# A change to a kernel

A Trainium2 kernel in raw Bass. Each change is traced through the code before it is run; then its result is given, and at the end why.

## The inputs

From the reference program:

~~~python
D_MODEL = 2048
BATCH = 1
SEQ = 256
DEPTH = 2
N_MIXERS = 2
N_RET_LAYERS = (DEPTH + 1) // 2
N_NSA_LAYERS = DEPTH // 2
EPS = 1e-6
NEG_INF = -1e30
FORCE_SCORE = 1e4
RET_HEADS = 8
RET_DK = D_MODEL // RET_HEADS
RET_DV = 2 * RET_DK
RET_QK_W = RET_HEADS * RET_DK
RET_V_W = RET_HEADS * RET_DV
RET_IN = 2 * RET_QK_W + 2 * RET_V_W
RET_CHUNK = 128
NSA_HEADS = 16
NSA_GROUPS = 4
NSA_REP = NSA_HEADS // NSA_GROUPS
NSA_DH = D_MODEL // NSA_HEADS
NSA_WIDTH = NSA_HEADS * NSA_DH
NSA_KV = NSA_GROUPS * NSA_DH
NSA_BRANCHES = 3
NSA_IN = NSA_WIDTH + 6 * NSA_KV + NSA_HEADS * NSA_BRANCHES + NSA_WIDTH
CMP_LEN = 32
CMP_STRIDE = 16
SLC_BLOCK = 64
TOP_N = 16
WINDOW = 512
Q_BLOCK = 128
kernel_name = "interleaved_retention_nsa_gated_hybrid"
_drawn_inputs = setup_inputs
def setup_inputs(seed: int = 0) -> dict:
    key = jax.random.key(seed)
    ks = jax.random.split(key, 14)
    nrm = lambda k, shape, scale: jax.random.normal(k, shape, jnp.float32) * scale
    return {
        "x": nrm(ks[0], (BATCH, SEQ, D_MODEL), 1.0),
        "norm_g": 1.0 + nrm(ks[1], (DEPTH, D_MODEL), 0.01),
        "ret_w_in": nrm(ks[2], (N_RET_LAYERS, D_MODEL, RET_IN), D_MODEL ** -0.5),
        "ret_w_out": nrm(ks[3], (N_RET_LAYERS, RET_V_W, D_MODEL), RET_V_W ** -0.5),
        "nsa_w_in": nrm(ks[4], (N_NSA_LAYERS, D_MODEL, NSA_IN), D_MODEL ** -0.5),
        "nsa_cmp_pos_k": nrm(ks[5], (N_NSA_LAYERS, CMP_LEN, NSA_DH), 0.1),
        "nsa_cmp_w1_k": nrm(ks[6], (N_NSA_LAYERS, CMP_LEN * NSA_DH, NSA_DH), (CMP_LEN * NSA_DH) ** -0.5),
        "nsa_cmp_w2_k": nrm(ks[7], (N_NSA_LAYERS, NSA_DH, NSA_DH), NSA_DH ** -0.5),
        "nsa_cmp_pos_v": nrm(ks[8], (N_NSA_LAYERS, CMP_LEN, NSA_DH), 0.1),
        "nsa_cmp_w1_v": nrm(ks[9], (N_NSA_LAYERS, CMP_LEN * NSA_DH, NSA_DH), (CMP_LEN * NSA_DH) ** -0.5),
        "nsa_cmp_w2_v": nrm(ks[10], (N_NSA_LAYERS, NSA_DH, NSA_DH), NSA_DH ** -0.5),
        "nsa_w_out": nrm(ks[11], (N_NSA_LAYERS, NSA_WIDTH, D_MODEL), NSA_WIDTH ** -0.5),
        "final_g": 1.0 + nrm(ks[12], (D_MODEL,), 0.01),
    }
def setup_inputs(seed=0):
    import zlib
    import numpy as np
    out = dict(_drawn_inputs(seed))
    spreads = {}
    factors = {'norm_g': 4.853, 'nsa_cmp_pos_k': 8.0, 'nsa_cmp_pos_v': 3.87, 'final_g': 5.806}
    for name, (base, spread) in spreads.items():
        noise = np.random.default_rng([zlib.crc32(name.encode()), seed]).standard_normal(out[name].shape)
        drawn = base * np.exp(spread * noise) if base else spread * noise
        out[name] = __import__('jax').numpy.asarray(drawn.astype(out[name].dtype))
    for name, factor in factors.items():
        out[name] = (out[name] * factor).astype(out[name].dtype)
    return out
~~~

## The kernel

This version passes the check below. Parts that the changes do not touch are left out, as marked.

~~~python
from contextlib import ExitStack
import concourse.bass as bass
from concourse import mybir
F32 = mybir.dt.float32
F32R = mybir.dt.float32r
ACT = mybir.ActivationFunctionType
ALU = mybir.AluOpType
AX = mybir.AxisListType
P = 128
EPS = 1e-6
COLS = 512
KPC = 4
RING = 4
BRANCHES = 3
CMP_LEN, CMP_STRIDE = 32, 16
RET_HEADS = 8
NSA_HEADS = 16
def known(n, value):
    return type(n) is int and n == value
def trunk(nc, x, norm_g, ret_w_in, ret_w_out, nsa_w_in, cmp_pos_k, cmp_w1_k, cmp_w2_k, cmp_pos_v,
          cmp_w1_v, cmp_w2_v, nsa_w_out, final_g, identity, decay, neg_slopes, distance,
          cmp_seen, out):
    _, S, D = x.shape
    TT = S // P
    KT = D // P
    H = RET_HEADS
    DK = D // H
    G = NSA_HEADS // 4
    R = NSA_HEADS // G
    DH = D // NSA_HEADS
    KV = G * DH
    NC = (S - CMP_LEN) // CMP_STRIDE + 1
    NG = NSA_HEADS * BRANCHES
    GATE_COL = D + 6 * KV
    Z_COL = GATE_COL + NG
    CG = D // COLS
# ... lines 37 to 46 left out
    with ExitStack() as ctx:
        def sb(name, shape, dt=F32):
            return ctx.enter_context(nc.sbuf_tensor(name, shape, dt))
        def sem(name):
            return ctx.enter_context(nc.semaphore(name))
        w_raw = sb("w_raw", [P, RING, KPC, COLS])
        w_hi = sb("w_hi", [P, RING, KPC, COLS], F32R)
        w_lo = sb("w_lo", [P, RING, KPC, COLS], F32R)
        hT = sb("hT", [P, KT, 2, S], F32R)
        yT_hi = sb("yT_hi", [P, KPC, S], F32R)
# ... lines 57 to 63 stand in the diff
        vw = sb("vw", [P, TT, KV])
# ... lines 65 to 68 left out
        cols = sb("cols", [P, 96])
        gates = sb("gates", [P, TT, NG])
# ... lines 71 to 73 left out
        rstd = sb("rstd", [P, 3, TT])
# ... lines 75 to 81 left out
        factor = sb("factor", [P, TT, BRANCHES])
# ... lines 83 to 88 stand in the diff
            for d in dims:
                n *= d
            v = arena[:, at:at + n]
            if len(dims) == 2:
                v = v.rearrange("p (a b) -> p a b", a=dims[0])
# ... lines 94 to 106 stand in the diff
        vw_row = vw[:, :, :].rearrange("p t n -> p (t n)")
        gate_w = vw_row[:, 0:KT * NG].rearrange("p (k n) -> p k n", k=KT)
# ... lines 109 to 112 left out
        silu_zT = piece(4096, R, S)
        y32 = silu_zT
        qhT = piece(5120, R, S)
# ... lines 116 to 119 left out
        final_gain = piece(0, D)
        gained = w_raw[:, :, 0:TT, :]
# ... lines 122 to 127 stand in the diff
        chunk_done = sem("chunk_done")
        acc_free = [sem("acc_free0"), sem("acc_free1")]
        x_in = [sem(f"x_in{j}") for j in range(CG)]
        ident_in, norm_g_in, pos_in, decays_in = sem("ident_in"), sem("norm_g_in"), sem("pos_in"), sem("decays_in")
        alibi_in = sem("alibi_in")
        w1_in, w2_in, gain_in = sem("w1_in"), sem("w2_in"), sem("gain_in")
        stored = sem("stored")
        cols_psum, cols_ready = sem("cols_psum"), sem("cols_ready")
# ... lines 136 to 143 stand in the diff
        yT_psum, yT_hi_done, yT_done = sem("yT_psum"), sem("yT_hi_done"), sem("yT_done")
        rstd_row_psum, rstd_row_ready = sem("rstd_row_psum"), sem("rstd_row_ready")
        window_ready, hid_psum, hid_ready, cmp_psum, cmp_ready = sem("window_ready"), sem("hid_psum"), sem("hid_ready"), sem("cmp_psum"), sem("cmp_ready")
# ... lines 147 to 150 left out
        pT_psum, pT_ready, v_now_ready, pv_psum = sem("pT_psum"), sem("pT_ready"), sem("v_now_ready"), sem("pv_psum")
        zT_ready = sem("zT_ready")
        y32_done, nsa_hi_done, nsa_yT_done = sem("y32_done"), sem("nsa_hi_done"), sem("nsa_yT_done")
# ... lines 154 to 201 stand in the diff
            def chunk(q, s, halves):
                if not known(q, 0):
                    sp.wait_ge(lo_done, 4 * q + s - 3)
                for to, src in halves:
                    sp.dma_start(to, src).then_inc(raw_in[s], 16)
# ... lines 207 to 254 left out
        def _(pool):
            pool.dma_start(stage[0:CMP_LEN, 1, 0:P], cmp_pos_k[0]).then_inc(pos_in, 16)
# ... lines 257 to 263 stand in the diff
            pool.wait_ge(const_made, 1)
            def token_factor(n, tiles, step):
                pool.wait_ge(meansq_done, step + 1)
# ... lines 267 to 303 left out
        def _(act):
# ... lines 305 to 337 left out
            for i in range(2):
                act.copy(w_hi[:, 0, 2 * i:2 * i + 2, :], w_raw[:, 0, 2 * i:2 * i + 2, :]).then_inc((first_hi, hi_done)[i], 1)
            norm_high(0, 1)
# ... lines 341 to 346 stand in the diff
                for i in range(2):
                    act.copy(to[:, 2 * i:2 * i + 2, :], side[2 + i][:, :].rearrange("p (a b) -> p a b", a=2)).then_inc(yT_hi_done, 1)
            def retention(h):
                first = known(h, 0)
                q = ret_q(h)
                n0 = 4 * q
                for c in range(12 if first else RET_C):
                    ahead(q, c)
                    if first and c < 2:
# ... lines 356 to 377 stand in the diff
                        ins.then_inc(y_ready, 1)
                    if c == 0 and not first:
# ... lines 380 to 404 left out
            for c in range(4 * KV_GROUPS):
# ... lines 406 to 408 left out
                if c == 3:
# ... lines 410 to 415 stand in the diff
                    n = 0 if c == 6 else 1
# ... lines 417 to 421 left out
                if c == 16:
                    act.wait_ge(w1_in, 32)
                    act.copy(yT_hi[:, 0:3, :].rearrange("p a b -> p (a b)"), gate_w.rearrange("p a b -> p (a b)")).then_inc(gw_hi, 1)
# ... lines 425 to 432 stand in the diff
                act.wait_ge(pT_psum, R * g + r + 1)
                for b in range(2):
                    act.copy(pT[:, b, :, r * P:(r + 1) * P], side[b][:, 0:3 * P].rearrange("p (a b) -> p a b", a=3))
# ... lines 436 to 442 stand in the diff
                    act.wait_ge(*out_projected(g))
# ... lines 444 to 447 left out
            def sparse(g):
                q = nsa_q(g)
                kinds = nsa_chunks(g)
# ... lines 451 to 462 stand in the diff
            sparse(0)
            with act.Fori(1, G - 1) as g:
# ... lines 465 to 480 left out
        def _(dve):
# ... lines 482 to 494 left out
            def mean_square(n):
                dve.wait_ge(squares_done, CG * n + CG)
                if n:
                    dve.wait_ge(rstd_done, n)
                dve.tensor_reduce(meansq[:, :], sumsq[:, :, :], AX.X, ALU.add).then_inc(meansq_done, 1)
            def add_residual(chunk, pair, j):
# ... lines 501 to 521 stand in the diff
            norm_low(0, 0)
            for i in range(2):
                dve.wait_ge((first_hi, hi_done)[i], 1)
                half = slice(2 * i, 2 * i + 2)
                dve.tensor_tensor(w_lo[:, 0, half, :], w_raw[:, 0, half, :], w_hi[:, 0, half, :].bitcast(F32), ALU.subtract).then_inc((first_lo, lo_done)[i], 1)
            norm_low(0, 1)
            low(0, 1)
            dve.wait_ge(cols_psum, 2)
            dve.tensor_copy(cols[:, 2 * KT:96], acc[1][1][:, 0:2 * CMP_LEN]).then_inc(cols_ready, 1)
            def head_stats(h):
                dve.wait_ge(o_psum, h + 1)
                for t in range(TT):
                    dve.bn_stats(bn6[:, t, :], side[t][:, :]).then_inc(stats_done, 1)
                dve.wait_ge(stats_done, TT * h + TT)
                if known(h, 0):
                    dve.wait_ge(table_loaded, 1)
                    dve.wait_ge(rstd_done, 1)
                dve.tensor_scalar(eps[:, :], meansq[:, :], EPS, None, ALU.mult)
# ... lines 540 to 546 stand in the diff
                                                   op0=ALU.subtract, op1=ALU.mult)
                ins.then_inc(side_read, 1)
            def low_yT(h):
                hi, lo = last_head_yT if known(h, H - 1) else (yT_hi, yT_lo)
# ... lines 551 to 555 left out
            def retention(h):
                first = known(h, 0)
                q = ret_q(h)
                for c in range(12 if first else RET_C):
                    ahead(q, c)
                    if first and c < 2:
                        norm_low(0, 2 + c)
# ... lines 563 to 570 stand in the diff
                            dve.wait_ge(decays_in, 16)
                            dve.wait_ge(rstd_done, 1)
                        mask = decays[:, bass.ds(h, 1), :].rearrange("p a b -> p (a b)")
# ... lines 574 to 584 stand in the diff
                        low_yT(h - 1)
                    if c == 14 and known(h, H - 1):
                        low_yT(h)
            retention(0)
            with dve.Fori(1, H - 1) as h:
                retention(h)
# ... lines 591 to 601 stand in the diff
                    dve.wait_ge(hid_psum, n)
# ... lines 603 to 635 left out
                ins.then_inc(prob_ready, 1)
# ... lines 637 to 643 stand in the diff
                if c == 1:
                    mean_square(1)
                if c in (3, 7, 11, 19, 23):
                    if c == 3:
                        dve.wait_ge(rstd_row_ready, 1)
                    if c == 7:
# ... lines 650 to 661 stand in the diff
                                      yT_hi[:, 0:3, :].rearrange("p a b -> p (a b)").bitcast(F32), ALU.subtract).then_inc(gw_done, 1)
                if c == 25:
                    dve.wait_ge(gatesT_psum, 1)
                    dve.tensor_copy(gatesT, acc[0][0][0:NG, 0:S]).then_inc(gatesT_ready, 1)
                if c == FIRST_SCORES:
# ... lines 667 to 673 stand in the diff
                    head_probs(0, 0)
# ... lines 675 to 680 left out
            def low_y(g):
                hi, lo = group_yT(g)
# ... lines 683 to 686 left out
            def sparse(g):
                q = nsa_q(g)
                kinds = nsa_chunks(g)
                at = SLOTS[len(kinds)]
                for c, kind in enumerate(kinds):
# ... lines 692 to 696 left out
                    if c == at["values"]:
                        combine(g)
# ... lines 699 to 709 stand in the diff
                        head_scores(g + 1, 0)
# ... lines 711 to 731 left out
            for t in range(TT):
# ... lines 733 to 742 left out
                dve.tensor_reduce(meansq[:, t:t + 1], sumsq[:, t:t + 1, :], AX.X, ALU.add).then_inc(meansq_done, 1)
                dve.wait_ge(rstd_done, 3 + t)
                at = gained[:, 0:2, t, :]
# ... lines 746 to 800 stand in the diff
                else:
# ... lines 802 to 804 left out
                for i in range(KPC):
                    k = KPC * j + i
                    for t in range(TT):
                        at = (i % 2) * S + t * P
# ... lines 809 to 822 left out
            pe.transpose(acc[1][1][:, 0:2 * CMP_LEN], stage[0:2 * CMP_LEN, 1, 0:P], ident[0:2 * CMP_LEN, 0:2 * CMP_LEN]).then_inc(cols_psum, 1)
# ... lines 824 to 841 stand in the diff
                            pe.wait_ge(hT_done, CG)
                        for i in range(2):
                            pe.matmul(side[2][:, 0:2 * P], kT[:, i, 0:P], qT[:, i, :], start=(i == 0), stop=(i == 1))
                        for i in range(2):
                            ins = pe.matmul(side[2][:, 2 * P:3 * P], kT[:, i, P:2 * P], qT[:, i, P:2 * P], start=(i == 0), stop=(i == 1))
# ... lines 847 to 867 stand in the diff
                pe.wait_ge(y_ready, h + 1)
                transpose_tiles(y_sb, (2, 3)).then_inc(yT_psum, 1)
            retention(0)
            with pe.Fori(1, H - 1) as h:
# ... lines 872 to 882 stand in the diff
                u = R * g + r
                if not known(u, 0):
                    pe.wait_ge(score_read, u)
# ... lines 886 to 895 stand in the diff
                    for t, (a, z) in enumerate(FULL):
                        ins = pe.matmul(side[2 + b][:, a - extra:z], qhT[:, r, t * P:(t + 1) * P], keys[:, 0:z - a + extra], start=True, stop=True)
                ins.then_inc(score_psum, 1)
            for c in range(4 * KV_GROUPS):
# ... lines 900 to 906 stand in the diff
                    pe.wait_ge(rstd_done, 2)
                    pe.wait_ge(hT_done, 2 * CG - 1)
# ... lines 909 to 918 left out
                if c in (6, 10):
# ... lines 920 to 924 left out
                    else:
                        pe.wait_ge(cmp_ready, 1)
                        for g in range(G):
                            ins = pe.matmul(side[3][0:NC, g * DH:(g + 1) * DH], hidden[:, g * NC:(g + 1) * NC], w2[:, :], start=True, stop=True)
# ... lines 929 to 935 stand in the diff
                        w = slice(k * NG, k * NG + P)
# ... lines 937 to 947 left out
                    head_scores(0, 0)
# ... lines 949 to 955 stand in the diff
                        pe.transpose(side[b][:, i * P:(i + 1) * P], prob[:, b, at:at + P], ident[:, :])
                    ins = pe.transpose(side[b][0:NC, 3 * P:4 * P], prob[:, 0, CMP_AT[b]:CMP_AT[b] + NC], ident[:, :])
                ins.then_inc(pT_psum, 1)
            def weighted_values(g):
# ... lines 960 to 962 left out
                for t, tiles in enumerate((((0, 0),), ((1, 0), (2, 1)))):
                    first = True
# ... lines 965 to 970 left out
            def sparse(g):
                q = nsa_q(g)
                u0, u1 = nsa_uses(g)
                kinds = nsa_chunks(g)
                at = SLOTS[len(kinds)]
                last = "q" not in kinds
# ... lines 977 to 991 stand in the diff
                        head_scores(g, at["scores"].index(c) + 1)
# ... lines 993 to 995 left out
# ... lines 996 to 1004 stand in the diff
def shape_constants(S, NC):
# ... lines 1006 to 1036 left out
    S = given["x"].shape[1]
# ... lines 1038 to 1045 left out
~~~

## The check

Each version is built for the chip and then run in the instruction-level simulator with its race detector on. The run must end, and the outputs must be finite and agree with the reference within bounds. A version can fail by a data race, a semaphore race, a deadlock, NaN or inf, wrong values, a read of memory that it has not written, or a refusal by the build. The simulator fills memory that was never written with NaN and refuses most reads of bytes that still belong to an earlier tile. The race detector takes semaphore waits and drains, with what follows from them, as order. Queue order serves between TensorE's matmuls and transposes, except in the row-tile case below; on another engine it does not order a compute instruction's write after an earlier compute instruction's read, whatever the distance. It also counts as data races, when nothing orders them, two engines on one PSUM bank and 32-partition quadrant, reads included; two matmuls from different row tiles of one tiling mode into one bank and quadrant; and two Pool instructions in which different Q7 cores both read or both write the same 16 partitions, the cores being counted from each operand's start partition. A wait on an engine's compute instruction covers its earlier compute instructions. Most reads of SBUF or PSUM bytes last written under another tensor's name are refused, padding included.

## Change 1, to the kernel above

~~~diff
--- before.py
+++ after.py
@@ -57,7 +57,9 @@
         yT_lo = sb("yT_lo", [P, KPC, S], F32R)
         res = sb("res", [P, TT, D])
         stage = sb("stage", [P, TT, COLS])
-        rstd_row = stage[:, 0, 0:S]
+        stage_row = stage[:, :, :].rearrange("p t n -> p (t n)")
+        rstd_row = stage_row[:, 3 * S:4 * S]
+        low_part = [stage_row[:, i * S:(i + 1) * S] for i in range(3)]
         ksT = sb("ksT", [P, G, NC + S])
         kwT = sb("kwT", [P, G, S])
         vs = sb("vs", [P, TT, KV])
@@ -83,6 +85,19 @@
         hT_hi, hT_lo = hT[:, :, 0, :], hT[:, :, 1, :]
         last_head_yT = hT_hi[:, KT - KPC:KT, :], hT_lo[:, KT - KPC:KT, :]
         last_group_yT = hT_hi[:, 0:KPC, :], hT_lo[:, 0:KPC, :]
+        with ExitStack() as first_layer:
+            def early(name, shape, dt=F32):
+                return first_layer.enter_context(nc.sbuf_tensor(name, shape, dt))
+            decays = early("decays", [P, H, 2 * P])
+            v_hi = early("v_hi", [P, TT, COLS], F32R)
+            v_lo = early("v_lo", [P, TT, COLS], F32R)
+            silu_gate = early("silu_gate", [P, TT, COLS])
+            qT = early("qT", [P, 2, S])
+            kT = early("kT", [P, 2, S])
+            sT = early("sT", [P, 3 * P])
+            sT_hi = early("sT_hi", [P, 3 * P], F32R)
+            sT_lo = early("sT_lo", [P, 3 * P], F32R)
+        y_sb = silu_gate
         arena = sb("arena", [P, 7616])
         def piece(at, *dims):
             n = 1
@@ -94,13 +109,6 @@
             if len(dims) == 3:
                 v = v.rearrange("p (a b c) -> p a b c", a=dims[0], b=dims[1])
             return v
-        decays = piece(0, H, 2 * P)
-        v_sb = piece(2048, TT, COLS)
-        silu_gate = piece(3072, TT, COLS)
-        y_sb = piece(4096, TT, COLS)
-        qT = piece(5120, 2, S)
-        kT = piece(5632, 2, S)
-        sT = piece(6144, 3 * P)
         w1 = piece(0, CMP_LEN, DH)
         rawT = piece(4096, G, S)
         window = piece(5120, CMP_LEN, G * NC)
@@ -122,6 +130,7 @@
         pair_banks = [[ctx.enter_context(nc.psum_tensor(f"acc{a}{t}", [P, COLS], F32)) for t in range(TT)] for a in range(2)]
         side = [ctx.enter_context(nc.psum_tensor(f"side{i}", [P, COLS], F32)) for i in range(4)]
         acc = pair_banks + [side[0:2]]
+        parts = [pair_banks[m // 2][m % 2] for m in range(4)]
         raw_in = [sem(f"raw_in{s}") for s in range(RING)]
         hi_done, lo_done = sem("hi_done"), sem("lo_done")
         first_hi, first_lo = sem("first_hi"), sem("first_lo")
@@ -136,8 +145,10 @@
         hT_psum, hT_hi_done, hT_done = sem("hT_psum"), sem("hT_hi_done"), sem("hT_done")
         squares_done, meansq_done, rstd_step, rstd_done = sem("squares_done"), sem("meansq_done"), sem("rstd_step"), sem("rstd_done")
         const_made, table_loaded = sem("const_made"), sem("table_loaded")
-        qT_ready = sem("qT_ready")
-        sT_psum, sT_ready, o_psum = sem("sT_psum"), sem("sT_ready"), sem("o_psum")
+        part_done, low_copied, scaled = sem("part_done"), sem("low_copied"), sem("scaled")
+        v_taken = sem("v_taken")
+        sT_psum, sT_masked, sT_hi_done, sT_ready, o_psum = sem("sT_psum"), sem("sT_masked"), sem("sT_hi_done"), sem("sT_ready"), sem("o_psum")
+        v_hi_done = sem("v_hi_done")
         stats_done, mv_done, head_rstd_step, head_rstd_done = sem("stats_done"), sem("mv_done"), sem("head_rstd_step"), sem("head_rstd_done")
         side_read = sem("side_read")
         y_ready = sem("y_ready")
@@ -154,48 +165,40 @@
         last_tile0, last_added = sem("last_tile0"), sem("last_added")
         gained_done, final_dve, final_act = sem("gained_done"), sem("final_dve"), sem("final_act")
         RET_C = 16
-        RET_OUT_PAIR = (1, 0, 1, 2)
         def ret_q(h):
             return 4 * h - 1 if not known(h, 0) else 0
         RET_TAIL_Q = 4 * H - 1
         KV_Q = RET_TAIL_Q + 1
         KV_COLS = [D + i * KV for i in range(4)] + [0, D + 4 * KV, D + 5 * KV]
         KV_GROUPS = len(KV_COLS)
-        def kv_taken(i):
-            pair = (i + 1) % 2
-            return acc_free[pair], KV_USES[pair] + i // 2 + 1
-        def q_taken(g):
-            return (acc_free[0], nsa_uses(g)[0] + 1)
-        def z_taken(g):
-            return (acc_free[1], nsa_uses(g)[1] + 1)
         def nsa_q(g):
             return KV_Q + KV_GROUPS + 3 * g - (0 if known(g, 0) else 1)
         NSA_TAIL_Q = nsa_q(G - 1) + 2
         def nsa_chunks(g):
             return ["z"] * 4 + ([] if known(g, G - 1) else ["q"] * 4) + ([] if known(g, 0) else ["out"] * 4)
+        def bank_free(pair, bank, uses):
+            return acc_free[pair], 2 * uses - 1 + bank
         def ret_uses(h):
-            return (3 * h - 1, 3 * h - 2) if not known(h, 0) else (0, 0)
-        RET_TAIL_USES = (3 * H - 1, 3 * H - 2)
-        def side_reads(h):
-            return 2 * h - 1
-        KV_USES = (RET_TAIL_USES[0] + 2, RET_TAIL_USES[1] + 2)
-        NSA_USES = (KV_USES[0] + 4, KV_USES[1] + 4)
+            return 4 * h - 2 if not known(h, 0) else 0
+        RET_TAIL_USES = 4 * H - 2
+        KV_T = {0: 0, 1: 1, 2: 2, 4: 3, 5: 4}
+        KV_USES = RET_TAIL_USES + 2
+        NSA_USES = (KV_USES + len(KV_T) + 1, KV_USES + len(KV_T))
         def nsa_uses(g):
-            first = known(g, 0)
-            return tuple(u if first else u + 3 * g - 2 for u in NSA_USES)
+            return tuple(u if known(g, 0) else u + 4 * g - 2 for u in NSA_USES)
+        def z_at(g):
+            return H + len(KV_T) + 2 * g
         SLOTS = {12: dict(scores=(1, 3, 5), factors=(2, 4, 6), probsT=(1, 3, 5, 7), values=8, next=10, next_factors=11),
                  8: dict(scores=(0, 2, 4), factors=(1, 3, 5), probsT=(0, 2, 4, 6), values=7, next=7, next_factors=8)}
         FIRST_SCORES = 4 * KV_GROUPS - 3
-        NSA_TAIL_USES = (nsa_uses(G - 1)[0] + 2, nsa_uses(G - 1)[1] + 3)
-        def out_pair(g, j):
-            return j % 2 if known(g, G - 1) else (j + 1) % 2
+        NSA_TAIL_USES = tuple(u + 3 for u in nsa_uses(G - 1))
         def out_projected(g):
             return chunk_done, 4 * nsa_q(g) + len(nsa_chunks(g))
         def group_yT(g):
             return last_group_yT if known(g, G - 1) else (yT_hi, yT_lo)
         def added(n, j):
-            pair = (j + n) % 2
-            return acc_free[pair], (RET_TAIL_USES if n == 1 else NSA_TAIL_USES)[pair] + j // 2 + 1
+            pair = j % 2
+            return bank_free(pair, 1, (RET_TAIL_USES if n == 1 else NSA_TAIL_USES[pair]) + j // 2 + 1)
         block = ctx.enter_context(nc.Block())
         @block.sync
         def _(sp):
@@ -257,7 +260,7 @@
             pool.dma_start(stage[CMP_LEN:2 * CMP_LEN, 1, 0:P], cmp_pos_v[0]).then_inc(pos_in, 16)
             pool.memset(minus_half[:, :], -0.5).then_inc(const_made, 1)
             pool.wait_ge(x_in[CG - 1], 16)
-            pool.dma_start(decays, decay).then_inc(decays_in, 16)
+            pool.dma_start(decays[:, :, :], decay).then_inc(decays_in, 16)
             pool.dma_start(slopes[:, :], neg_slopes).then_inc(alibi_in, 16)
             pool.dma_start(dist[:, :], distance).then_inc(alibi_in, 16)
             pool.dma_start(seen[:, :], cmp_seen).then_inc(alibi_in, 16)
@@ -341,6 +344,12 @@
             high(0, 1)
             squares(0, 0)
             squares(0, 1)
+            def take_low(at, chunk, first_two):
+                for m in range(4):
+                    act.wait_ge(*((part_done, 3 * at + m + 1) if m < 3 else (chunk_done, chunk)))
+                    if m == 3:
+                        act.wait_ge(*bank_free(0, 0, first_two))
+                    act.copy(low_part[m % 3], parts[m][:, S:2 * S]).then_inc(low_copied, 1)
             def high_yT(h):
                 act.wait_ge(yT_psum, h + 1)
                 to = last_head_yT[0] if known(h, H - 1) else yT_hi
@@ -356,22 +365,22 @@
                         norm_high(0, 2 + c)
                         squares(0, 2 + c)
                     if c == 3:
-                        act.wait_ge(chunk_done, n0 + 4)
-                        act.copy(qT, acc[0][0][:, :].rearrange("p (a b) -> p a b", a=2)).then_inc(qT_ready, 1)
+                        take_low(h, n0 + 4, ret_uses(h) + 1)
+                    if c == 6:
+                        act.wait_ge(sT_masked, h + 1)
+                        act.copy(sT_hi[:, :], sT[:, :]).then_inc(sT_hi_done, 1)
                     if c == 7:
                         act.wait_ge(chunk_done, n0 + 8)
                         if first:
                             act.wait_ge(rstd_done, 1)
                         for t in range(TT):
-                            ins = act.activation(v_sb[:, t, :], acc[1][t][:, :], ACT.Copy, scale=rstd[:, 0, t:t + 1])
-                        ins.then_inc(acc_free[1], 1)
+                            act.activation(v_hi[:, t, :], acc[0][t][:, :], ACT.Copy, scale=rstd[:, 0, t:t + 1]).then_inc(v_hi_done, 1)
                     if c == 11:
                         act.wait_ge(chunk_done, n0 + 12)
                         for t in range(TT):
-                            ins = act.activation(silu_gate[:, t, :], acc[0][t][:, :], ACT.Silu, scale=rstd[:, 0, t:t + 1])
-                        ins.then_inc(acc_free[0], 1)
+                            act.activation(silu_gate[:, t, :], acc[1][t][:, :], ACT.Silu, scale=rstd[:, 0, t:t + 1]).then_inc(acc_free[1], 1)
                     if c == (11 if first else 12):
-                        act.wait_ge(side_read, 1 if first else side_reads(h) + 1)
+                        act.wait_ge(side_read, h + 1)
                         act.wait_ge(head_rstd_done, h + 1)
                         for t in range(TT):
                             ins = act.activation(y_sb[:, t, :], y_sb[:, t, :], ACT.Copy, scale=head_rstd[:, t:t + 1])
@@ -410,6 +419,9 @@
                     act.wait_ge(rstd_row_psum, 1)
                     act.wait_ge(squares_done, 2 * CG)
                     act.copy(rstd_row, side[0][:, 0:S]).then_inc(rstd_row_ready, 1)
+                if c % 4 == 3 and c // 4 in KV_T:
+                    i = KV_T[c // 4]
+                    take_low(H + i, 4 * KV_Q + c + 1, KV_USES + i + 1)
                 if c in (5, 9):
                     compress(0 if c == 5 else 1)
                 if c in (6, 10):
@@ -425,8 +437,7 @@
                 if c == 26:
                     act.wait_ge(gates_psum, 1)
                     for t in range(TT):
-                        ins = act.activation(gates[:, t, :], acc[0][1][:, t * NG:(t + 1) * NG], ACT.Sigmoid, scale=rstd[:, 1, t:t + 1])
-                    ins.then_inc(acc_free[0], 1)
+                        act.activation(gates[:, t, :], acc[0][1][:, t * NG:(t + 1) * NG], ACT.Sigmoid, scale=rstd[:, 1, t:t + 1]).then_inc(acc_free[0], 1)
                 if c == FIRST_SCORES:
                     head_exps(0, 0)
             def take_pT(g, r):
@@ -436,7 +447,7 @@
                     ins = act.copy(pTc[0:NC, b, r * P:(r + 1) * P], side[b][0:NC, 3 * P:4 * P])
                 ins.then_inc(pT_ready, 1)
             def silu_z(g):
-                act.wait_ge(*z_taken(g))
+                act.wait_ge(scaled, z_at(g) - H + 1)
                 act.activation(silu_zT, silu_zT, ACT.Silu).then_inc(zT_ready, 1)
             def high_y(g):
                 if not known(g, 0) and not known(g, G - 1):
@@ -451,12 +462,16 @@
                 at = SLOTS[len(kinds)]
                 for c, kind in enumerate(kinds):
                     ahead(q, c)
-                    if c == 4:
-                        silu_z(g)
+                    if c == 3:
+                        take_low(z_at(g), 4 * q + 4, nsa_uses(g)[0] + 1)
+                    if c == 7 and "q" in kinds:
+                        take_low(z_at(g) + 1, 4 * q + 8, nsa_uses(g)[0] + 2)
                     if c in at["probsT"]:
                         take_pT(g, at["probsT"].index(c))
                     if c in at["scores"]:
                         head_exps(g, at["scores"].index(c) + 1)
+                    if c == 5:
+                        silu_z(g)
                     if c == at["next"] and "q" in kinds:
                         head_exps(g + 1, 0)
                 high_y(g)
@@ -501,21 +516,21 @@
                 dve.wait_ge(chunk_done, chunk + 1)
                 for t in range(TT):
                     at = res[:, t, j * COLS:(j + 1) * COLS]
-                    ins = dve.tensor_tensor(at, acc[pair][t][:, :], at, ALU.add)
-                ins.then_inc(acc_free[pair] if pair < 2 else side_read, 1)
-            def take(chunk, pair, to, layer):
+                    dve.tensor_tensor(at, acc[pair][t][:, :], at, ALU.add).then_inc(acc_free[pair], 1)
+            def take_v(chunk, to):
                 dve.wait_ge(chunk_done, chunk)
-                dve.wait_ge(rstd_done, layer + 1)
                 for t in range(TT):
-                    ins = dve.tensor_scalar(to[:, t, :], acc[pair][t][:, :], rstd[:, layer, t:t + 1], None, ALU.mult)
-                ins.then_inc(acc_free[pair], 1)
-            def take_T(chunk, pair, to, scale=1.0):
-                dve.wait_ge(chunk_done, chunk)
-                for i in range(2):
-                    row = bass.AP(rstd_row.tensor, rstd_row.offset, [rstd_row.ap[0], [0, 2], [1, S]])
-                    ins = dve.scalar_tensor_tensor(out=to[:, 2 * i:2 * i + 2, :], in0=acc[pair][i][:, :].rearrange("p (a b) -> p a b", a=2),
-                                                   scalar=scale, in1=row, op0=ALU.mult, op1=ALU.mult)
-                ins.then_inc(acc_free[pair], 1)
+                    ins = dve.tensor_scalar(to[:, t, :], side[t][:, :], rstd[:, 1, t:t + 1], None, ALU.mult)
+                ins.then_inc(v_taken, 1)
+            def take_T(at, *to):
+                for m in range(4):
+                    dve.wait_ge(low_copied, 4 * at + m + 1)
+                    dve.tensor_tensor(to[m], parts[m][:, 0:S], low_part[m % 3], ALU.add).then_inc(acc_free[m // 2], 1)
+            def scale_T(to, uses, scale=1.0):
+                row = bass.AP(rstd_row.tensor, rstd_row.offset, [rstd_row.ap[0], [0, 4], [1, S]])
+                for pair in range(2):
+                    dve.wait_ge(*bank_free(pair, 1, uses[pair]))
+                dve.scalar_tensor_tensor(out=to, in0=to, scalar=scale, in1=row, op0=ALU.mult, op1=ALU.mult).then_inc(scaled, 1)
             dve.wait_ge(cols_psum, 1)
             dve.tensor_copy(cols[:, 0:2 * KT], acc[1][0][:, 0:2 * KT]).then_inc(cols_ready, 1)
             dve.wait_ge(cols_ready, 1)
@@ -540,7 +555,7 @@
                 for t in range(TT):
                     dve.bn_aggr(mv[:, t, :], bn6[:, t, :]).then_inc(mv_done, 1)
             def head_y(h):
-                dve.wait_ge(acc_free[0], ret_uses(h)[0] + 2)
+                dve.wait_ge(*bank_free(1, 1, ret_uses(h) + 2))
                 dve.wait_ge(mv_done, TT * h + TT)
                 for t in range(TT):
                     ins = dve.scalar_tensor_tensor(out=y_sb[:, t, :], in0=side[t][:, :], scalar=mv[:, t, 0:1], in1=silu_gate[:, t, :],
@@ -563,8 +578,7 @@
                     if first and c == 1:
                         mean_square(0)
                     if c == 3:
-                        dve.wait_ge(chunk_done, 4 * q + 4)
-                        dve.tensor_copy(kT, acc[0][1][:, :].rearrange("p (a b) -> p a b", a=2)).then_inc(acc_free[0], 1)
+                        take_T(h, qT[:, 0, :], qT[:, 1, :], kT[:, 0, :], kT[:, 1, :])
                     if c == 5:
                         dve.wait_ge(sT_psum, h + 1)
                         if first:
@@ -574,11 +588,19 @@
                         for t, (a, z) in enumerate(((0, 2 * P), (2 * P, 3 * P))):
                             ins = dve.scalar_tensor_tensor(out=sT[:, a:z], in0=side[2][:, a:z], scalar=rstd[:, 0, t:t + 1], in1=mask[:, 0:z - a],
                                                            op0=ALU.mult, op1=ALU.mult)
-                        ins.then_inc(sT_ready, 1)
+                        ins.then_inc(sT_masked, 1)
+                    if c == 6:
+                        dve.wait_ge(sT_hi_done, h + 1)
+                        dve.tensor_tensor(sT_lo[:, :], sT[:, :], sT_hi[:, :].bitcast(F32), ALU.subtract).then_inc(sT_ready, 1)
+                    if c == 7:
+                        for t in range(TT):
+                            dve.wait_ge(v_hi_done, TT * h + t + 1)
+                            dve.scalar_tensor_tensor(out=v_lo[:, t, :], in0=acc[0][t][:, :], scalar=rstd[:, 0, t:t + 1],
+                                                     in1=v_hi[:, t, :].bitcast(F32), op0=ALU.mult, op1=ALU.subtract).then_inc(acc_free[0], 1)
                     if c == 8:
                         head_stats(h)
                     if c >= 12:
-                        add_residual(4 * q + c, RET_OUT_PAIR[c - 12], c - 12)
+                        add_residual(4 * q + c, c % 2, c - 12)
                     if c == (11 if first else 12):
                         head_y(h)
                     if c == 0 and not first:
@@ -591,11 +613,11 @@
             retention(H - 1)
             for j in range(CG):
                 ahead(RET_TAIL_Q, j)
-                add_residual(4 * RET_TAIL_Q + j, (j + 1) % 2, j)
+                add_residual(4 * RET_TAIL_Q + j, j % 2, j)
                 if j:
                     norm_low(1, j - 1)
             def make_window(n):
-                dve.wait_ge(*kv_taken(n))
+                dve.wait_ge(scaled, n + 1)
                 if n == 0:
                     dve.wait_ge(cols_ready, 2)
                 if n:
@@ -637,7 +659,7 @@
             for c in range(4 * KV_GROUPS):
                 n = 4 * KV_Q + c + 1
                 if c == 27:
-                    take(n, 1, vw, 1)
+                    take_v(n, vw)
                 ahead(KV_Q, c)
                 if c == 0:
                     norm_low(1, 3)
@@ -650,12 +672,14 @@
                         dve.wait_ge(window_ready, 1)
                     if c == 19:
                         dve.wait_ge(hid_psum, 2)
-                    to = {3: rawT, 7: rawT, 11: ksT[:, :, NC:NC + S], 19: qhT, 23: kwT}[c]
-                    take_T(n, (c // 4 + 1) % 2, to, float(DH) ** -0.5 if c == 19 else 1.0)
+                    i = KV_T[c // 4]
+                    to = (rawT, rawT, ksT[:, :, NC:NC + S], qhT, kwT[:, :, :])[i]
+                    take_T(H + i, *(to[:, m, :] for m in range(4)))
+                    scale_T(to, (KV_USES + i + 1, KV_USES + i + 1), float(DH) ** -0.5 if c == 19 else 1.0)
                 if c in (4, 8):
                     make_window(c // 4 - 1)
                 if c == 15:
-                    take(n, 0, vs, 1)
+                    take_v(n, vs)
                 if c == 17:
                     dve.wait_ge(gw_hi, 1)
                     dve.tensor_tensor(yT_lo[:, 0:3, :].rearrange("p a b -> p (a b)"), gate_w.rearrange("p a b -> p (a b)"),
@@ -667,7 +691,7 @@
                     dve.wait_ge(alibi_in, 48)
                     head_scores(0, 0)
                 if c == 27:
-                    dve.wait_ge(acc_free[0], NSA_USES[0])
+                    dve.wait_ge(*bank_free(0, 1, NSA_USES[0]))
                     cmp_gates = gates[:, 0, 0:NG:BRANCHES]
                     dve.tensor_scalar(cmp_gates, cmp_gates, seen[:, 0:1], None, ALU.mult).then_inc(gates_ready, 1)
                     dve.wait_ge(gates_ready, 1)
@@ -699,11 +723,15 @@
                         if "q" not in kinds:
                             low_y(g)
                     if kind == "out":
-                        add_residual(4 * q + c, out_pair(g, c % 4), c % 4)
+                        add_residual(4 * q + c, c % 2, c % 4)
+                    u0, u1 = nsa_uses(g)
                     if c == 3:
-                        take_T(4 * q + 4, 1, silu_zT)
+                        take_T(z_at(g), *(silu_zT[:, m, :] for m in range(4)))
+                    if c == 4:
+                        scale_T(silu_zT, (u0 + 1, u1 + 1))
                     if c == 7 and "q" in kinds:
-                        take_T(4 * q + 8, 0, qhT, float(DH) ** -0.5)
+                        take_T(z_at(g) + 1, *(qhT[:, m, :] for m in range(4)))
+                        scale_T(qhT, (u0 + 2, u1 + 2), float(DH) ** -0.5)
                     if c in at["scores"]:
                         head_scores(g, at["scores"].index(c) + 1)
                     if c == at["next"] and "q" in kinds:
@@ -746,55 +774,52 @@
                 dve.tensor_scalar(at, at, rstd[:, 2, t:t + 1], None, ALU.mult).then_inc(final_dve, 1)
         @block.tensor
         def _(pe):
-            def chunk(q, s, xT_hi, xT_lo, k0, pair, start, stop, tile_ready=None, between=None, tile0_done=None):
+            def chunk(q, s, xT_hi, xT_lo, k0, banks, start, stop, free=None, tile_ready=None, between=None, tile0_done=None):
                 n = 4 * q + s
-                by_halves = known(n, 0)
-                pe.wait_ge(*((first_lo, 1) if by_halves else (lo_done, n + 1)))
+                pe.wait_ge(lo_done, n + 1)
                 for t in range(TT):
                     if t == 1 and between:
                         between()
+                    if free:
+                        pe.wait_ge(*free(t))
                     if tile_ready:
                         pe.wait_ge(tile_ready[0], tile_ready[1] + t)
                     tok = slice(t * P, (t + 1) * P)
                     for i in range(KPC):
                         a, z = start and i == 0, stop and i == KPC - 1
-                        if by_halves and t == 0 and i == KPC // 2:
-                            pe.wait_ge(lo_done, 1)
-                        o = acc[pair][t][:, :]
+                        o = banks[t][:, :]
                         pe.matmul(o, xT_hi[:, k0 + i, tok], w_hi[:, s, i, :], start=a, stop=False)
                         pe.matmul(o, xT_hi[:, k0 + i, tok], w_lo[:, s, i, :], start=False, stop=False)
                         ins = pe.matmul(o, xT_lo[:, k0 + i, tok], w_hi[:, s, i, :], start=False, stop=z)
                     if t == 0 and tile0_done:
                         ins.then_inc(tile0_done, 1)
                 ins.then_inc(chunk_done, 1)
-            def in_chunk(q, c, pair, uses, between=None):
+            def in_chunk(q, c, banks, free):
                 s = c % RING
-                if s == 0 and not known(uses, 0):
-                    pe.wait_ge(acc_free[pair], uses)
-                chunk(q, s, hT_hi, hT_lo, KPC * s, pair, s == 0, s == RING - 1, None, between)
-            def chunk_T(q, c, pair, uses, between=None):
+                chunk(q, s, hT_hi, hT_lo, KPC * s, banks, s == 0, s == RING - 1, free if s == 0 else None)
+            def chunk_T(q, c, uses, between=None):
                 s = c % RING
-                if s == 0 and not known(uses, 0):
-                    pe.wait_ge(acc_free[pair], uses)
                 n = 4 * q + s
                 by_halves = known(n, 0)
                 pe.wait_ge(*((first_lo, 1) if by_halves else (lo_done, n + 1)))
-                for i in range(KPC):
-                    k = KPC * s + i
-                    if i == KPC // 2 and between:
+                for m in range(4):
+                    if m == 2 and between:
                         between()
-                    if by_halves and i == KPC // 2:
-                        pe.wait_ge(lo_done, 1)
-                    for m in range(4):
-                        o = acc[pair][m // 2][:, (m % 2) * S:(m % 2 + 1) * S]
-                        w = slice(m * P, (m + 1) * P)
-                        pe.matmul(o, w_hi[:, s, i, w], hT[:, k, 0, :], start=(k == 0 and m % 2 == 0), stop=False)
-                        pe.matmul(o, w_hi[:, s, i, w], hT[:, k, 1, :], start=False, stop=False)
-                        ins = pe.matmul(o, w_lo[:, s, i, w], hT[:, k, 0, :], start=False, stop=(k == KT - 1 and m % 2 == 1))
+                    if s == 0 and not known(uses[0], 0):
+                        pe.wait_ge(*bank_free(m // 2, m % 2, uses[m // 2]))
+                    w = slice(m * P, (m + 1) * P)
+                    for i in range(KPC):
+                        k = KPC * s + i
+                        if by_halves and m == 0 and i == KPC // 2:
+                            pe.wait_ge(lo_done, 1)
+                        pe.matmul(parts[m][:, :], w_hi[:, s, i, w], hT[:, k, :, :], start=(k == 0), stop=False)
+                        ins = pe.matmul(parts[m][:, 0:S], w_lo[:, s, i, w], hT[:, k, 0, :], start=False, stop=(k == KT - 1))
+                    if s == RING - 1 and m < 3:
+                        ins.then_inc(part_done, 1)
                 ins.then_inc(chunk_done, 1)
-            def out_chunk(q, j, pair, free, uses, hi=yT_hi, lo=yT_lo, tile_ready=None, between=None, tile0_done=None):
-                pe.wait_ge(free, uses)
-                chunk(q, j, hi, lo, 0, pair, True, True, tile_ready, between, tile0_done)
+            def out_chunk(q, j, uses, hi=yT_hi, lo=yT_lo, tile_ready=None, between=None, tile0_done=None):
+                pair = j % 2
+                chunk(q, j, hi, lo, 0, acc[pair], True, True, lambda t: bank_free(pair, t, uses), tile_ready, between, tile0_done)
             def transpose_norm(layer, j):
                 if layer == 0:
                     pe.wait_ge(x_in[j], 16)
@@ -824,18 +849,22 @@
             def retention(h):
                 first = known(h, 0)
                 q = ret_q(h)
-                u0, u1 = ret_uses(h)
+                u = ret_uses(h)
                 for c in range(12):
                     if first and c < 4:
                         pe.wait_ge(hT_done, c + 1)
-                    (chunk_T if c < 4 else in_chunk)(q + c // 4, c, (0, 1, 0)[c // 4], (u0, u1, u0 + 1)[c // 4])
+                    if c < 4:
+                        chunk_T(q, c, (u, u))
+                    else:
+                        pair = c // 4 - 1
+                        in_chunk(q + c // 4, c, acc[pair], lambda t: bank_free(pair, t, u + 1))
                     if first and c < 2:
                         transpose_norm(0, 2 + c)
                     if c == 0 and not first:
                         transpose_y(h - 1)
                     if c == 4:
-                        pe.wait_ge(qT_ready, h + 1)
-                        pe.wait_ge(acc_free[0], u0 + 1)
+                        for pair in range(2):
+                            pe.wait_ge(*bank_free(pair, 1, u + 1))
                         if not first:
                             pe.wait_ge(yT_done, h)
                         else:
@@ -847,21 +876,21 @@
                         ins.then_inc(sT_psum, 1)
                     if c == 8:
                         pe.wait_ge(sT_ready, h + 1)
-                        pe.wait_ge(acc_free[1], u1 + 1)
+                        pe.wait_ge(*bank_free(0, 1, u + 2))
                         if not first:
-                            pe.wait_ge(side_read, side_reads(h))
-                        pe.matmul(side[0][:, :], sT[:, 0:P], v_sb[:, 0, :], start=True, stop=True)
-                        pe.matmul(side[1][:, :], sT[:, P:2 * P], v_sb[:, 0, :], start=True, stop=False)
-                        pe.matmul(side[1][:, :], sT[:, 2 * P:3 * P], v_sb[:, 1, :], start=False, stop=True).then_inc(o_psum, 1)
+                            pe.wait_ge(side_read, h)
+                        for t, tiles in enumerate((((0, 0),), ((P, 0), (2 * P, 1)))):
+                            for n, (at, keys) in enumerate(tiles):
+                                w = slice(at, at + P)
+                                pe.matmul(side[t][:, :], sT_hi[:, w], v_hi[:, keys, :], start=(n == 0), stop=False)
+                                pe.matmul(side[t][:, :], sT_hi[:, w], v_lo[:, keys, :], start=False, stop=False)
+                                ins = pe.matmul(side[t][:, :], sT_lo[:, w], v_hi[:, keys, :], start=False, stop=(n == t))
+                        ins.then_inc(o_psum, 1)
                 if not first:
                     for j in range(CG):
                         if j == 0:
                             pe.wait_ge(yT_done, h)
-                        if j < 3:
-                            pair, uses = RET_OUT_PAIR[j], (u1 + 1, u0 + 2, u1 + 2)[j]
-                            out_chunk(q + 3, j, pair, acc_free[pair], uses)
-                        else:
-                            out_chunk(q + 3, j, 2, side_read, side_reads(h) + 1)
+                        out_chunk(q + 3, j, u + 2 + j // 2)
                         if j == 2 and known(h, H - 1):
                             transpose_y(h)
             def transpose_y(h):
@@ -872,11 +901,10 @@
                 retention(h)
             retention(H - 1)
             pe.wait_ge(yT_done, H)
-            u0, u1 = RET_TAIL_USES
             for j in range(CG):
-                out_chunk(RET_TAIL_Q, j, (j + 1) % 2, acc_free[(j + 1) % 2], (u1, u0, u1 + 1, u0 + 1)[j], *last_head_yT)
+                out_chunk(RET_TAIL_Q, j, RET_TAIL_USES + j // 2, *last_head_yT)
                 if j == 1:
-                    pe.wait_ge(side_read, 2 * H - 1)
+                    pe.wait_ge(side_read, H)
                 if j:
                     transpose_norm(1, j - 1)
             def head_scores(g, r):
@@ -886,10 +914,9 @@
                 if r == 0:
                     if known(g, 0):
                         pe.wait_ge(cmp_ready, 2)
-                        for i in (2, 4, 5):
-                            pe.wait_ge(*kv_taken(i))
+                        pe.wait_ge(scaled, len(KV_T))
                     else:
-                        pe.wait_ge(*q_taken(g - 1))
+                        pe.wait_ge(scaled, z_at(g) - H)
                         pe.wait_ge(y32_done, TT * g)
                 for b, (keysT, extra) in enumerate(((ksT, NC), (kwT, 0))):
                     keys = keysT[:, bass.ds(g, 1), :].rearrange("p a b -> p (a b)")
@@ -900,7 +927,10 @@
                 i = c // 4
                 if c < 4:
                     pe.wait_ge(hT_done, CG + c + 1)
-                (in_chunk if i in (3, 6) else chunk_T)(KV_Q + i, c, (i + 1) % 2, (KV_USES[1] + i // 2, KV_USES[0] + i // 2)[i % 2])
+                if i in KV_T:
+                    chunk_T(KV_Q + i, c, (KV_USES + KV_T[i], KV_USES + KV_T[i]))
+                else:
+                    in_chunk(KV_Q + i, c, acc[2], (lambda t: (v_taken, 1)) if i == 6 else (lambda t: (rstd_row_ready, 1)))
                 if c == 0:
                     transpose_norm(1, 3)
                 if c == 2:
@@ -929,7 +959,7 @@
                         ins.then_inc(cmp_psum, 1)
                 if c == 24:
                     pe.wait_ge(gw_done, 1)
-                    pe.wait_ge(acc_free[0], NSA_USES[0] - 1)
+                    pe.wait_ge(*bank_free(0, 1, NSA_USES[0] - 1))
                     ghi = yT_hi[:, :, :].rearrange("p a b -> p (a b)")
                     glo = yT_lo[:, :, :].rearrange("p a b -> p (a b)")
                     for k in range(KT):
@@ -949,7 +979,9 @@
             def transpose_probs(g, r):
                 u = R * g + r
                 pe.wait_ge(prob_ready, u + 1)
-                if not known(u, 0):
+                if known(u, 0):
+                    pe.wait_ge(v_taken, 2)
+                else:
                     pe.wait_ge(pT_ready, u)
                 for b in range(2):
                     for i, at in enumerate((FULL[0][0], FULL[1][0], FULL[1][0] + P)):
@@ -977,15 +1009,15 @@
                 for c, kind in enumerate(kinds):
                     step = (lambda: weighted_values(g)) if c == at["values"] else None
                     if kind == "z":
-                        chunk_T(q, c, 1, u1)
+                        chunk_T(q, c, (u0, u1))
                     elif kind == "q":
-                        chunk_T(q + 1, c, 0, u0, step)
+                        chunk_T(q + 1, c, (u0 + 1, u1 + 1), step)
                     else:
                         j = c % 4
-                        uses = (u0, u1 + 1, u0 + 1, u1 + 2)[j] if last else (u1 + 1, u0 + 1, u1 + 2, u0 + 2)[j]
+                        uses = (u0, u1)[j % 2] + (1 if last else 2) + j // 2
                         if j == 0:
                             pe.wait_ge(nsa_yT_done, TT * g)
-                        out_chunk(q + c // 4, j, out_pair(g, j), acc_free[out_pair(g, j)], uses, between=step)
+                        out_chunk(q + c // 4, j, uses, between=step)
                     if c in at["probsT"]:
                         transpose_probs(g, at["probsT"].index(c))
                     if c in at["scores"]:
@@ -996,9 +1028,8 @@
             with pe.Fori(1, G - 1) as g:
                 sparse(g)
             sparse(G - 1)
-            u0, u1 = NSA_TAIL_USES
             for j in range(CG):
-                out_chunk(NSA_TAIL_Q, j, j % 2, acc_free[j % 2], (u0, u1, u0 + 1, u1 + 1)[j], *group_yT(G - 1), (nsa_yT_done, TT * G - 1) if j == 0 else None,
+                out_chunk(NSA_TAIL_Q, j, NSA_TAIL_USES[j % 2] + j // 2, *group_yT(G - 1), (nsa_yT_done, TT * G - 1) if j == 0 else None,
                           tile0_done=last_tile0 if j == CG - 1 else None)
 _INS = ["x", "norm_g", "ret_w_in", "ret_w_out", "nsa_w_in", "nsa_cmp_pos_k", "nsa_cmp_w1_k", "nsa_cmp_w2_k",
         "nsa_cmp_pos_v", "nsa_cmp_w1_v", "nsa_cmp_w2_v", "nsa_w_out", "final_g"]
~~~

### Trace

**Step 1: the diff, hunk by hunk.**
- `stage` (4 KiB per partition): `rstd_row` moves to columns 768 to 1023 of `stage_row`. `low_part[0..2]` takes 0 to 767.
- The `first_layer` stack holds `decays`, `v_hi`, `v_lo`, `silu_gate`, `qT`, `kT`, `sT`, `sT_hi`, `sT_lo`, and closes before `arena`. `y_sb` is now `silu_gate`.
- `parts` names `acc[0][0]`, `acc[0][1]`, `acc[1][0]`, `acc[1][1]`.
- New semaphores: `part_done`, `low_copied`, `scaled`, `v_taken`, `sT_masked`, `sT_hi_done`, `v_hi_done`. `qT_ready` goes.
- `bank_free` counts `acc_free` once per bank, and the use counts are rewritten.
- ACT: `take_low`, the `sT_hi` copy, `v_hi`, gate on pair 1, `silu_z` on `scaled`.
- DVE: `take_v`, `take_T`, `scale_T`, `sT_lo`, `v_lo`, residual pairs `j % 2`.
- PE: `chunk_T` fills one whole bank per `m`. V goes to pair 0 and the gate to pair 1. The V chunks of the second layer use `acc[2]`, which is `side[0:2]`.

**Step 2: the overlaid space.** The early tensors add up to 2048 + 1024 + 1024 + 1024 + 512 + 512 + 3·384 = 7296 floats. `arena` holds 7616, so it covers them once the stack closes, and growth is small. Names differ between the layers, but `w1`, `rawT` and `qhT` are written under `arena` before use in the printed lines. Nothing fails here.

**Step 3: bank counts in the retention layer.** Head 0: `take_T` increments `acc_free[0]` for m = 0, 1 and `acc_free[1]` for m = 2, 3, one use each. `v_lo` adds two to `acc_free[0]`, and Silu adds two to `acc_free[1]`. That is two uses per pair. Head 1 has `ret_uses` = 4·1 − 2 = 2, which agrees. A later head adds two output uses per pair, four in all. After head 7 the count is 30 = `RET_TAIL_USES`, and the tail brings 32 = `KV_USES`. Waits of `2 * uses - 1 + bank` match one increment per bank.

**Step 4: `take_low` against `take_T`.** For m = 3 ACT reuses `low_part[0]`. Is the DVE read of m = 0 finished? `act.wait_ge(*bank_free(0, 0, first_two))` asks, for head 0, `acc_free[0] >= 1`, the increment of m = 0. The next take needs `part_done`, whose chunk at s = 0 waited for all four banks. Both reuses are covered. Each DVE add takes one PSUM input and one SBUF input, which the PSUM page of the Trainium skill allows.

**Step 5: `sT` and V.** ACT copies `sT_hi` after `sT_masked`, and DVE forms `sT_lo` after `sT_hi_done`. PE waits `sT_ready`, and `bank_free(0, 1, u + 2)` for both `v_lo` tiles. ACT and DVE read `acc[0][t]` in turn, through `v_hi_done`. `stop=(n == t)` ends both groups at their last matmul. These hold.

**Step 6: the first use of each bank.** `chunk_T` waits for a bank only when the count is not zero: `if s == 0 and not known(uses[0], 0)`. Head 0 passes `(0, 0)`, so no bank wait is made. Before the change, `chunk_T` of head 0 wrote `acc[0]` only. Now m = 2 and m = 3 write `parts[2]` = `acc[1][0]` and `parts[3]` = `acc[1][1]` in the very first chunk. Had anyone used those banks already? Yes: the prologue transposes go there. `dve.tensor_copy(cols[:, 0:2 * KT], acc[1][0][:, 0:2 * KT])` reads one, and `dve.tensor_copy(cols[:, 2 * KT:96], acc[1][1][:, 0:2 * CMP_LEN])` reads the other.

**Step 7: is the `acc[1][0]` copy ordered before m = 2?** That copy stands on DVE before `norm_low(0, 0)` and the first `w_lo` halves. DVE itself waits `cols_ready` 1 right after it. PE waits `hT_done` 1, `first_lo` 1 and `lo_done` 1, all raised later by DVE. The order holds for that bank.

**Step 8: is the `acc[1][1]` copy ordered before m = 3?** DVE's printed order is:
- `norm_low(0, 0)`;
- the two halves of `w_lo`, ending in `first_lo` = 1 and `lo_done` = 1;
- `norm_low(0, 1)` and `low(0, 1)`;
- `dve.wait_ge(cols_psum, 2)`;
- the copy out of `acc[1][1]`, which raises `cols_ready` to 2.

PE issues `pe.transpose(acc[1][1][:, 0:2 * CMP_LEN], ...)` with the second `cols_psum` increment, and `retention(0)` is its next work. At c = 0 it waits `hT_done` ≥ 1, then `first_lo` ≥ 1, then at m = 0, i = 2 `lo_done` ≥ 1. None of these comes after the copy: `hT_done` 1 belongs to block 0 and `lo_done` 1 to chunk 0, both earlier on DVE. For m = 1, 2 and 3 no wait follows, as `uses[0]` is 0 and `between` is None.

So `pe.matmul(parts[3][:, :], ..., start=(k == 0))` writes the whole of `acc[1][1]`, and nothing orders it after DVE's read of columns 0 to 63. The access is also TensorE writing a bank from which VectorE reads, on the same partitions. By the PSUM page of the Trainium skill, such an overlap raises `PSUM_COLLISION`, whatever the addresses.

**Step 9: could another path close it?** PE's wait for `hT_done` 2 stands at c = 1, after all of chunk 0, and even that value precedes the copy. ACT does not wait for `cols_ready` 2 in the printed prologue, and its compute signals there reach PE only through DVE's earlier steps. The only printed wait for `cols_ready` 2 is in `make_window`, in the second layer. In the old order the first pair 1 write came at c = 4, after `hT_done` 4, whose increment lies past the copy on DVE. Moving the q and k products onto pair 1 took that order away.

**Step 10: remaining places, briefly.** Second layer: `KV_T` gives five uses per pair and `NSA_USES` = (38, 37), the extra one being the gates on pair 0. z and q add one each and the outputs two, so a middle group adds four; consistent. V in `acc[2]` waits for `rstd_row_ready` and then for `v_taken`. Whether `squares` writes into `stage`, next to the new `low_part`, stands in left-out lines and is not judged.

**Step 11: weighing.** The unordered pair in step 8 comes first, in the opening chunk of head 0, and needs no unlucky schedule for a detector that follows waits. Counts and operand rules elsewhere appear sound. The forecast is a data race on PSUM bank `acc[1][1]`, between PE's first m = 3 matmul and DVE's copy into `cols`.

Verdict before the run: it fails with a data race (chance of passing: 6 in 100).

### Result

The version failed with a data race.

~~~text
PsumBankConflict: PSUM bank conflict (core 0): DVE READ(acc11) and the earlier PE WRITE(acc11) both use PSUM bank 3, partitions 0-31, and nothing orders them: the earlier instruction is PE instruction #45 and engine DVE is only synchronized with PE instructions through #18.
Prior Instruction I-2906 :  PE Matmult out=[dt.float32@acc11_set:[[512, 128], [1, 512]]] in=[dt.float32r@hT_set+512:[[8192, 128], [1, 512]], dt.float32r@w_hi_set+896:[[8192, 128], [1, 128]]] start_tensor_calc=False stop_tensor_calc=False tile_size=(128, 128) tile_position=(0, 0) 
Current Instruction I-1750 : DVE TensorCopy wait:S[cols_psum]>=2 out=[dt.float32@cols_set+32:[[96, 128], [1, 64]]] in=[dt.float32@acc11_set:[[512, 128], [1, 64]]]  update:S[cols_ready]++1
~~~

## Trying a fix

Step 8 found this fault: PE #45 is an `m == 3` matmul of head 0's first chunk into `acc11` (`w_hi_set+896` is 512 + 384), and DVE's `TensorCopy` into `cols_set+32` is known only to follow PE #18. PE needs `cols_ready` at 2.

~~~diff
--- before.py
+++ after.py
@@ -366,4 +366,6 @@
                         squares(0, 2 + c)
                     if c == 3:
+                        if first:
+                            act.wait_ge(squares_done, CG)
                         take_low(h, n0 + 4, ret_uses(h) + 1)
                     if c == 6:
@@ -808,4 +810,6 @@
                     if s == 0 and not known(uses[0], 0):
                         pe.wait_ge(*bank_free(m // 2, m % 2, uses[m // 2]))
+                    if by_halves and m == 3:
+                        pe.wait_ge(cols_ready, 2)
                     w = slice(m * P, (m + 1) * P)
                     for i in range(KPC):
~~~

`cols_ready` reaches 2 only after the copy, which needs none of chunk 0's results, so the wait orders bank 3 without a cycle. The `squares_done` wait guards `low_part`, should the left-out `squares` write into `stage`, as the wait before the `rstd_row` copy suggests; ACT issues those squares earlier. The remaining risk is a later fault that this race hid, in the rewritten bank counts or in left-out users of `stage` and `arena`. Chance of passing: 66 in 100.

The patched version passed the check.

The patched version passes, so the fault is cured: head 0's first matmul into `acc[1][1]` now follows the copy out of it. It was not run on a chip. The wait holds PE's m = 3 products of chunk 0 until DVE has done `norm_low(0, 1)`, `low(0, 1)` and the copy. The `squares_done` line guesses at the left-out `squares`, and no run tested either hunk alone.

## Why change 1 failed

A matmul's write and another engine's read of one PSUM bank and 32-partition quadrant must be ordered, by waits or by what follows from them; where the read has to come first, the matmul must be ordered after it. The rule is the check's own and the PSUM page's. In the passing kernel `chunk_T` at head 0 wrote pair 0 only, and after the prologue pair 1 was next written at c = 4, after PE's wait for `hT_done` 4.

A chip could be harmed, depending on timing: an overlap raises `PSUM_COLLISION`, and a late copy would read matmul output.

The trace in hindsight. The forecast was right. Step 8 decided it: it listed DVE's order, found the copy after `lo_done` = 1 and saw that "For m = 1, 2 and 3 no wait follows". One detail is false, in step 9: change 1 moves only the k products (m = 2 and 3) onto pair 1, while the q products stay on pair 0. Step 2 says more than is printed, since no printed line writes `w1`. Neither touches the verdict. Recounted: 7296 floats, 30 and 32 uses, (38, 37), 64 columns; all stand. Step 11 names "PE's first m = 3 matmul"; the message prints the i = 1 one, which has no wait either. That `hT_done` 1 comes from block 0 rests on the left-out body of `norm_low`; the message's "only synchronized with PE instructions through #18" bears out the missing order.

To carry over. When a change sends the first matmuls to PSUM banks that prologue transposes used, and the first use skips the bank-free wait, check that PE first waits for the copy that empties each such bank, or for something ordered after that copy.
